# A change to a kernel

A Trainium2 kernel in raw Bass. Each change is traced through the code before it is run; then its result is given, and at the end why.

## The inputs

From the reference program:

~~~python
D_MODEL = 1024
BATCH = 1
SEQ = 1024
DEPTH = 1
D_MIX = D_MODEL
A_GROUPS = 8
A_GROUP_DIM = 64
A_WIDTH = A_GROUPS * A_GROUP_DIM
A_CONV = 3
DN_HEADS = 4
DN_HEAD_DIM = 128
DN_WIDTH = DN_HEADS * DN_HEAD_DIM
DN_CONV = 4
CHUNK = 64
D_FF = 2816
FF_CONV = 3
P_IN = 3 * A_WIDTH + 4 * DN_WIDTH + 2 * DN_HEADS
N_MOD = 6
EPS = 1e-6
kernel_name = "hybrid_shortconv_gdn_convffn_adaln"
_drawn_inputs = setup_inputs
def setup_inputs(seed: int = 0) -> dict:
    key = jax.random.key(seed)
    ks = jax.random.split(key, 20)
    f32 = jnp.float32
    def nrm(k, shape, s):
        return jax.random.normal(k, shape, f32) * s
    def gain(k, shape):
        return 1.0 + 0.02 * jax.random.normal(k, shape, f32)
    dt = jnp.exp(jax.random.uniform(ks[10], (DEPTH, DN_HEADS), f32, math.log(1e-3), math.log(1e-1)))
    return {
        'x': nrm(ks[0], (BATCH, SEQ, D_MODEL), 1.0),
        'c': nrm(ks[1], (BATCH, D_MODEL), 1.0),
        'ada_w': nrm(ks[2], (DEPTH, D_MODEL, N_MOD * D_MODEL), 0.5 * D_MODEL ** -0.5),
        'ada_b': nrm(ks[3], (DEPTH, N_MOD * D_MODEL), 0.02),
        'norm1_w': gain(ks[4], (DEPTH, D_MODEL)),
        'w_in': nrm(ks[5], (DEPTH, D_MODEL, P_IN), D_MODEL ** -0.5),
        'conv_a_w': nrm(ks[6], (DEPTH, A_CONV, A_WIDTH), A_CONV ** -0.5),
        'norm_a_w': gain(ks[7], (DEPTH, A_WIDTH)),
        'conv_qkv_w': nrm(ks[8], (DEPTH, DN_CONV, 3 * DN_WIDTH), DN_CONV ** -0.5),
        'a_log': jnp.log(jax.random.uniform(ks[9], (DEPTH, DN_HEADS), f32, 1.0, 16.0)),
        'dt_bias': dt + jnp.log(-jnp.expm1(-dt)),
        'norm_dn_w': gain(ks[11], (DEPTH, DN_HEAD_DIM)),
        'w_out': nrm(ks[12], (DEPTH, D_MIX, D_MODEL), D_MIX ** -0.5),
        'norm2_w': gain(ks[13], (DEPTH, D_MODEL)),
        'w_up': nrm(ks[14], (DEPTH, D_MODEL, 2 * D_FF), D_MODEL ** -0.5),
        'conv_ff_w': nrm(ks[15], (DEPTH, FF_CONV, 2 * D_FF), FF_CONV ** -0.5),
        'w_down': nrm(ks[16], (DEPTH, D_FF, D_MODEL), D_FF ** -0.5),
        'norm_f_w': gain(ks[17], (D_MODEL,)),
    }
def setup_inputs(seed=0):
    import zlib
    import numpy as np
    out = dict(_drawn_inputs(seed))
    spreads = {}
    factors = {'norm1_w': 6.676,
     'norm_a_w': 8.0,
     'a_log': 3.026,
     'norm_dn_w': 8.0,
     'norm2_w': 8.0,
     'norm_f_w': 2.887}
    for name, (base, spread) in spreads.items():
        noise = np.random.default_rng([zlib.crc32(name.encode()), seed]).standard_normal(out[name].shape)
        drawn = base * np.exp(spread * noise) if base else spread * noise
        out[name] = __import__('jax').numpy.asarray(drawn.astype(out[name].dtype))
    for name, factor in factors.items():
        out[name] = (out[name] * factor).astype(out[name].dtype)
    return out
~~~

## The kernel

This version passes the check below. Parts that the changes do not touch are left out, as marked.

~~~python
import math
from contextlib import ExitStack
import concourse.bass as bass
from concourse import mybir
F32 = mybir.dt.float32
F32R = mybir.dt.float32r
ALU = mybir.AluOpType
ACT = mybir.ActivationFunctionType
AX_X = mybir.AxisListType.X
P = 128
KIB = 1024
BANK = 512
def ds(start, n):
    return bass.ds(start, n)
def build_program(nc, x, c, ada_w, ada_b, norm1_w, w_in, conv_a_w, norm_a_w, conv_qkv_w, a_log,
                  dt_bias, norm_dn_w, w_out, norm2_w, w_up, conv_ff_w, w_down, norm_f_w, out):
    L, D = x.shape[1], x.shape[2]
# ... lines 18 to 20 left out
    NH = a_log.shape[1]
    KT = D // P
    TT = L // P
    AT = AW // P
    FT = DFF // P
    NMOD = ada_b.shape[1] // D
# ... lines 27 to 32 stand in the diff
        base = 16512 + 64
        def sb(name, offset, shape, dt=F32):
            return nc.alloc_sbuf_tensor_at(name, [P] + shape, dt, offset=offset)
# ... lines 36 to 38 left out
        o_w = base + 144 * KIB
# ... lines 40 to 42 left out
        k_t = sb("k_t", o_k, [NH, L])
# ... lines 44 to 46 left out
        cursor = [o_c]
# ... lines 48 to 53 left out
        ident = small("ident", [P])
        ones = small("ones", [P])
        causal = small("causal", [P])
# ... lines 57 to 63 stand in the diff
        col_a = small("col_a", [NA_ROWS])
# ... lines 65 to 81 left out
        beta = small("beta", [TT, NH])
# ... lines 83 to 88 stand in the diff
        rows_a = sb("rows_a", o_w + 24 * KIB, [P])
        rows_b = sb("rows_b", o_w + 24 * KIB + 512, [P])
# ... lines 91 to 114 left out
        pm_a = dn("pm_a", 3)
        pm_b = dn("pm_b", 4)
        lt = dn("lt", 5, 2)
        tm = dn("tm", 7, 2)
        um = dn("um", 9, 2)
# ... lines 120 to 124 left out
        rr = dn("rr", 20)
# ... lines 126 to 131 stand in the diff
                    sb("wo_split_6", o_w + 40 * KIB, [2, 2, D], F32R)]
        osq_room = sb("osq_room", o_w + 32 * KIB, [2, 2, BANK])
# ... lines 134 to 165 left out
        normf_row = sb("normf_row", base + 12 * KIB, [D])
        gate2_row = sb("gate2_row", base + 156 * KIB, [D])
# ... lines 168 to 173 stand in the diff
            return v if width is None else v.rearrange("p (q n) -> p q n", n=width)
        def sem(name):
            return ctx.enter_context(nc.semaphore(name))
        def sems(name, count):
            return [sem(f"{name}{n}") for n in range(count)]
        class s:
# ... lines 180 to 187 left out
            w_lo_done = sem("w_lo_done")
            ada_mm = sem("ada_mm")
# ... lines 190 to 193 left out
            ba_mm = sem("ba_mm")
            tile_mm = sem("tile_mm")
# ... lines 196 to 243 left out
            gates_ready = sem("gates_ready")
# ... lines 245 to 254 left out
            stat_ln = sem("stat_ln")
# ... lines 256 to 261 left out
            k_norm = sem("k_norm")
            conv_step = sem("conv_step")
# ... lines 264 to 267 left out
            dn_p_b = sem("dn_p_b")
# ... lines 269 to 271 left out
            dn_a = sem("dn_a")
# ... lines 273 to 277 left out
            dn_t1_copied = sem("dn_t1_copied")
# ... lines 279 to 285 stand in the diff
            ostat_ln = sem("ostat_ln")
# ... lines 287 to 295 left out
            rows_turned = sem("rows_turned")
# ... lines 297 to 312 stand in the diff
            dn_vn = sem("dn_vn")
# ... lines 314 to 319 left out
        def rows(ap):
# ... lines 321 to 335 left out
        UNITS = 2 * KT
        TH = TT // 2
# ... lines 338 to 342 left out
        def unit(store, part, u):
            half = u // KT
# ... lines 345 to 347 left out
        AX, AC, AB, K, Q, V, Z = range(7)
        NPOS = 7
        W_BASE = [2 * AW, AW, 0, 3 * AW + DNW, 3 * AW, 3 * AW + 2 * DNW, 3 * AW + 3 * DNW]
# ... lines 351 to 356 stand in the diff
        def use(pos, j):
            slot = W_SLOT[pos]
# ... lines 359 to 365 left out
        def slot_free(pos, j):
            before = [p for p in range(pos) if W_SLOT[p] == W_SLOT[pos]]
            if before:
# ... lines 369 to 381 stand in the diff
        def halves(ap, lev):
            b = 1 << lev
            return ap.rearrange("p h (a t n) -> p t (h a) n", t=2, n=b)
        def compact(ap, lev):
            return ap.rearrange("p (a n) -> p a n", n=1 << lev)
# ... lines 387 to 445 left out
        SUM_STEPS = 6
# ... lines 447 to 452 left out
        def _(sp):
# ... lines 454 to 480 left out
            def wait(sem, value):
                sp.wait_ge(sem, value)
                if not isinstance(value, int):
                    sp.sem_inc(s.sp_past_wait, 1)
# ... lines 485 to 511 left out
            sp.wait_ge(s.norm_lo_odd, UNITS // 2)
            sp.wait_ge(s.ba_mm, UNITS)
# ... lines 514 to 519 stand in the diff
                             allow_slow_non_contiguous=True).then_inc(s.rows_moved, 16)
            sp.wait_ge(s.tile_mm, NH * NPOS)
# ... lines 522 to 589 left out
        def _(pool):
            step = [0]
            def built(ins):
                step[0] += 1
                ins.then_inc(s.const_built, 1)
                pool.wait_ge(s.const_built, step[0])
# ... lines 596 to 646 left out
            def proj_round(j, last):
                for pos in range(1, NPOS):
                    proj_lo(pos, j)
                    for b in ADA_AFTER[pos - 1]:
                        ada_block(b, j)
                if not last:
                    proj_lo(AX, j + 1)
# ... lines 654 to 659 stand in the diff
# ... lines 660 to 673 left out
            def yb_lo(hd):
                pool.wait_ge(s.yb_hi, hd + 1)
                pool.tensor_tensor(h[:, :, 1, AT + hd, :], q_t[:, hd, :].rearrange("p (t n) -> p t n", n=P),
                                   h[:, :, 0, AT + hd, :].bitcast(F32), ALU.subtract).then_inc(s.yb_lo, 1)
# ... lines 678 to 694 stand in the diff
# ... lines 695 to 784 left out
        def _(act):
            def wait(sem, value):
                act.wait_ge(sem, value)
                if not isinstance(value, int):
                    act.sem_inc(s.act_past_wait, 1)
# ... lines 790 to 835 left out
            def proj_round(j, last):
                proj_hi(AC, j, j * NPOS)
                wait(s.tile_mm, j * NPOS + 1)
                act.activation(flat(a_t, j), bank(T_BANK[AX], 2), ACT.Copy).then_inc(s.ax_taken, 1)
                proj_hi(AB, j)
                wait(s.cx_ready, j + 1)
                tap(flat(a_t, j), cx[:, :], col_a, C_CA + 2 * AT + j, s.conv_tapped)
                proj_hi(K, j)
                wait(s.ya_raw, j + 1)
                wait(s.q_norm, j)
                squares_of(a_t, j, 0)
                proj_hi(Q, j, j * NPOS + 2)
                wait(s.tile_mm, j * NPOS + 4)
                tap(flat(k_t, j), bank(T_BANK[K], 2), col_b, C_QKV + 3 * 3 * NH + NH + j, s.conv_tapped)
                inverse_norm(3 * j, 1.0 / GROUP, None)
                proj_hi(V, j)
                wait(s.conv_step, 11 * j + 5)
                act.activation(flat(k_t, j), flat(k_t, j), ACT.Silu).then_inc(s.silu_done, 1)
                wait(s.silu_done, 3 * j + 1)
                wait(s.ya_norm, j + 1)
                squares_of(k_t, j, 1)
                wait(s.tile_mm, j * NPOS + 5)
                tap(flat(q_t, j), bank(T_BANK[Q], 2), col_b, C_QKV + 3 * 3 * NH + j, s.conv_tapped)
                proj_hi(Z, j)
                wait(s.conv_step, 11 * j + 8)
                act.activation(flat(q_t, j), flat(q_t, j), ACT.Silu).then_inc(s.silu_done, 1)
                wait(s.tile_mm, j * NPOS + 6)
                tap(flat(v_t, j), bank(T_BANK[V], 2), col_b, C_QKV + 3 * 3 * NH + 2 * NH + j, s.conv_tapped)
# ... lines 864 to 872 stand in the diff
                for half in range(2):
                    act.activation(flat(z_t, j)[:, half * BANK:(half + 1) * BANK], bank(T_BANK[Z] + half),
                                   ACT.Silu).then_inc(s.z_taken[half], 1)
                inverse_norm(3 * j + 2, 1.0, qscale_col)
# ... lines 877 to 882 left out
            def dn_step(n, slot, a, b, c):
# ... lines 884 to 938 left out
# ... lines 939 to 945 stand in the diff
            wait(s.dn_b, TT * B_STEPS)
# ... lines 947 to 1143 left out
        def _(dve):
# ... lines 1145 to 1166 left out
            for n in range(2, 4):
# ... lines 1168 to 1170 left out
                for k in range(1, KT):
# ... lines 1172 to 1178 stand in the diff
            dve.scalar_tensor_tensor(out=scale1[:, :], in0=mod[:, SC1:SC1 + KT], scalar=1.0,
# ... lines 1180 to 1182 left out
            for u in range(UNITS + 2):
# ... lines 1184 to 1194 left out
                if u >= 2 and u % 2:
                    v = u - 2
                    dve.wait_ge(s.norm_hi, v + 1)
                    dve.tensor_tensor(unit(h, 1, v), hf_unit(v), unit(h, 0, v).bitcast(F32),
                                      ALU.subtract).then_inc(s.norm_lo_odd, 1)
            for half in range(2):
# ... lines 1201 to 1207 stand in the diff
            dve.wait_ge(s.gate_rows_in, 32)
            dve.tensor_tensor(ba[:, :, NH:2 * NH], ba[:, :, NH:2 * NH],
                              gate_rows[:, 1:2, :].to_broadcast([P, TT, NH]), ALU.add).then_inc(s.gate_step, 1)
# ... lines 1211 to 1220 left out
            dve.scalar_tensor_tensor(out=g[:, :, :], in0=tmp_g[:, :, :], scalar=-1.0,
                                     in1=gate_rows[:, 0:1, :].to_broadcast([P, TT, NH]), op0=ALU.mult,
                                     op1=ALU.mult).then_inc(s.gate_step, 1)
# ... lines 1224 to 1230 stand in the diff
                dve.scalar_tensor_tensor(out=dst[:, lag:L], in0=src[:, 0:L - lag], scalar=weight,
                                         in1=dst[:, lag:L], op0=ALU.mult, op1=ALU.add).then_inc(done, 1)
            def conv4(j, dst, src, kind):
                col = C_QKV + kind * NH + j
                place = (1, 0, 2)[kind]
                steps = 11 * j + 2 + 3 * place
# ... lines 1237 to 1242 left out
            def squares_lo(store, j, n):
                dve.wait_ge(*((s.ya_raw, j + 1), (s.silu_done, 3 * j + 1), (s.silu_done, 3 * j + 2))[n])
                dve.wait_ge(*((s.q_norm, j), (s.ya_norm, j + 1), (s.k_norm, j + 1))[n])
                dve.tensor_tensor(sq[:, :], flat(store, j), flat(store, j), ALU.mult).then_inc(s.sq_raw, 1)
                dve.wait_ge(s.sq_raw, 3 * j + n + 1)
# ... lines 1248 to 1254 stand in the diff
                dve.wait_ge(s.conv_tapped, 4 * j + 1)
                conv_tap(flat(a_t, j), cx[:, :], col_a[:, ds(C_CA + AT + j, 1)], 1, s.conv_step)
                dve.wait_ge(s.conv_step, 11 * j + 1)
                conv_tap(flat(a_t, j), cx[:, :], col_a[:, ds(C_CA + j, 1)], 2, s.conv_step)
                dve.wait_ge(s.conv_step, 11 * j + 2)
                dve.wait_ge(s.tile_mm, j * NPOS + 3)
                dve.tensor_tensor(flat(a_t, j), bank(T_BANK[AB], 2), flat(a_t, j), ALU.mult).then_inc(s.ya_raw, 1)
                squares_lo(a_t, j, 0)
                conv4(j, flat(k_t, j), bank(T_BANK[K], 2), 1)
                dve.wait_ge(s.stat_rs, 3 * j + 1)
                dve.scalar_tensor_tensor(out=flat(a_t, j), in0=flat(a_t, j), scalar=col_a[:, ds(C_NA + j, 1)],
# ... lines 1266 to 1282 stand in the diff
                                     op1=ALU.mult).then_inc(s.mod_step, 1)
            def by_head(t):
                return t.unsqueeze(2).to_broadcast([P, NH, P])
            def chunk_cols(t, n):
# ... lines 1287 to 1319 stand in the diff
                    dve.wait_ge(s.dn_a, done + step)
                if b:
# ... lines 1322 to 1328 stand in the diff
                    after(A_SUM)
                    dve.tensor_tensor(dec[:, :, :], bank(0, 1, P), by_head(gc[:, :]), ALU.subtract).then_inc(s.dn_a, 1)
# ... lines 1331 to 1350 left out
                if a:
                    after(A_LT0)
                    dve.tensor_tensor(lt[:, slot, :, :], lt[:, slot, :, :], by_head(chunk_cols(beta, n)),
                                      ALU.mult).then_inc(s.dn_a, 1)
# ... lines 1355 to 1368 stand in the diff
                    dve.wait_ge(s.dn_kt, n + 1)
                    wait_reuse(dve, s.dn_o, n - 1)
                    dve.tensor_tensor(att[:, slot, :, :], bank(2, 1, P), dec[:, :, :], ALU.mult).then_inc(s.dn_a, 1)
# ... lines 1372 to 1379 left out
                if a:
                    dve.wait_ge(s.dn_kdec, n + 1)
                    wait_reuse(dve, s.dn_s, n - 1)
                    dve.tensor_tensor(kd[:, slot, :, :], bank(3, 1, P), by_head(kdec[:, :]),
# ... lines 1384 to 1399 stand in the diff
            dn_step(1, 1, True, True, False)
            with dve.Fori(0, TT // 2 - 1) as i:
# ... lines 1402 to 1581 left out
        def _(pe):
# ... lines 1583 to 1615 left out
            for blk in [4, 5, 6, 7, 0, 1, 2, 3, 8, 9, 10, 11, 12, 13, 14, 15]:
                n, cols = blk // 4, slice(blk % 4 * P, (blk % 4 + 1) * P)
# ... lines 1618 to 1623 left out
                for k in range(KT if n == 1 else 1):
# ... lines 1625 to 1631 stand in the diff
                    turn1(u + TURN_BANKS)
                beta_alpha(u)
            pe.wait_ge(s.ba_rows_ready, 2)
# ... lines 1635 to 1641 stand in the diff
# ... lines 1642 to 1645 left out
                for k in range(KT):
# ... lines 1647 to 1656 stand in the diff
                                      h_half(0, k, half), h_half(1, k, half)) for k in range(KT)])
                mm.then_inc(s.tile_mm, 1)
            def statistic(n, weights):
                pe.wait_ge(s.sq_ready, n + 1)
                pe.wait_ge(s.stat_ln, n)
                for half in range(2):
                    cols = slice(half * BANK, (half + 1) * BANK)
# ... lines 1664 to 1666 left out
            def ada_columns(j):
                pe.wait_ge(s.ada_summed, 8 * (j + 1))
                pe.wait_ge(s.mod_taken, j)
# ... lines 1670 to 1676 stand in the diff
                proj_tile(K, j, [(s.cx_ready, j + 1)] * 2)
                statistic(3 * j, group_ones_r)
# ... lines 1679 to 1691 stand in the diff
                if done is not None:
                    mm.then_inc(done, n)
            def level_p(lt_, tm_, p_bank, done):
                heads(bank(p_bank, 1, P), lt_, tm_, done)
            def level_t(lev, um_, pm, t_bank, done):
                first = lambda ap: ap.rearrange("p (a t n) -> p t a n", t=2, n=1 << lev)[:, 0, :, :]
                second = lambda ap: ap.rearrange("p (a t n) -> p t a n", t=2, n=1 << lev)[:, 1, :, :]
                half = P // 2
                dst = bank(t_bank)
                if lev < LEVELS - 1:
                    for hd in range(NH):
                        pe.matmul(dst[:, hd * half:(hd + 1) * half], um_[:, hd, :], first(pm[:, hd, :]),
                                  start=True, stop=True)
                for hd in range(NH):
                    mm = pe.matmul(dst[:, 2 * P + hd * half:2 * P + (hd + 1) * half], pm[:, hd, :],
                                   second(um_[:, hd, :]), start=True, stop=True)
                mm.then_inc(done, 1)
            def level_b(n, slot, index, part):
# ... lines 1710 to 1732 stand in the diff
                    wait_reuse(pe, s.dn_t1_copied, n)
# ... lines 1734 to 1747 left out
                if b:
# ... lines 1749 to 1755 stand in the diff
# ... lines 1756 to 1781 left out
                if c and not (isinstance(n, int) and n == TT + 1):
                    heads(bank(6, 1, P), kd[:, slot, :, :], vn, s.dn_s)
# ... lines 1784 to 1807 stand in the diff
                dn_step(2 * i + 3, 1, True, True, True)
            dn_step(TT, 0, False, True, True)
            dn_step(TT + 1, 1, False, False, True)
            def out_tile(n):
                group, half = n // (2 * TT), n % 2
                tt = n // 2 if group == 0 else ROWS2[n // 2 - TT]
                if n >= 4:
# ... lines 1815 to 1821 stand in the diff
# ... lines 1822 to 1824 left out
                dst = bank(n % 4)
                cols = slice(half * BANK, (half + 1) * BANK)
# ... lines 1827 to 1956 left out
~~~

## The check

Each version is built for the chip and then run in the instruction-level simulator with its race detector on. The run must end, and the outputs must be finite and agree with the reference within bounds. A version can fail by a data race, a semaphore race, a deadlock, NaN or inf, wrong values, a read of memory that it has not written, or a refusal by the build. The simulator fills memory that was never written with NaN and refuses most reads of bytes that still belong to an earlier tile.

## Change 1, to the kernel above

~~~diff
--- before.py
+++ after.py
@@ -27,6 +27,8 @@
     EPS = 1e-6
     GROUP = 64
     LEVELS = 7
+    SUB = 16
+    NB = P // SUB
     assert (L, D, AT, NH, DNW) == (1024, 1024, 4, 4, NH * P) and FT % 2 == 0
     ctx = ExitStack()
     with ctx:
@@ -57,7 +59,9 @@
         group_ones = small("group_ones", [P])
         ones_r = sb("ones_r", o_w + 52 * KIB, [P], F32R)
         group_ones_r = sb("group_ones_r", o_w + 52 * KIB + 4 * P, [P], F32R)
-        level_mask = sb("level_mask", o_w + 52 * KIB, [LEVELS, P])
+        B_LEVELS = list(range(int(math.log2(SUB)), LEVELS))
+        LB = len(B_LEVELS)
+        level_mask = sb("level_mask", o_w + 52 * KIB, [LB + 1, P])
         NA_ROWS = KT * 3 + NMOD * KT + AT + 1 + 3 * AT
         NB_ROWS = 4 * 3 * NH + 2 * FT
         NC_ROWS = 2 * 2 * FT
@@ -83,6 +87,10 @@
         neg_beta = small("neg_beta", [TT, NH])
         tmp_g = sb("tmp_g", o_w + 52 * KIB + 4 * LEVELS * P, [TT, NH])
         tmp_m = sb("tmp_m", o_w + 52 * KIB + 4 * LEVELS * P + 128, [TT, NH])
+        gate_by_head = sb("gate_by_head", cursor[0] - 4 * (TT * NH * 3 + 2 * NH + KT * 2 * NH + TT * 2 * NH),
+                       [2, NH * TT])
+        gate_lanes = sb("gate_lanes", cursor[0] - 4 * (TT * NH * 3 + 2 * NH + KT * 2 * NH), [2, 2, SUB])
+        gate_grid = sb("gate_grid", o_w + 54 * KIB, [2, P])
         gc = small("gc", [NH])
         kdec = small("kdec", [NH])
         cdec = small("cdec", [2, NH])
@@ -126,6 +134,13 @@
         vn = dn("vn", 21)
         st = dn("st", 22)
         vc = dn("vc", 23)
+        KK_ORDER = [0, 1, 3, 2]
+        kk_rows = [sb(f"kk_rows{hd}", o_w + o * KIB, [TT, P]) for hd, o in enumerate((16, 20, 32, 24))]
+        kk_lanes = sb("kk_lanes", o_w + 28 * KIB, [2, SUB, SUB])
+        lower_lanes = sb("lower_lanes", o_w + 30 * KIB, [2, SUB, SUB])
+        inv_lanes = sb("inv_lanes", o_w + 14 * KIB, [2, SUB, SUB])
+        sub_tmp = sb("sub_tmp", o_w + 12 * KIB, [2, SUB * SUB // 4])
+        inv_rows = sb("inv_rows", o_w + 54 * KIB, [NH, TT, SUB])
         h_room = sb("h_room", o_h, [TT, 2, 2, BANK])
         wo_split = [sb("wo_split_0", o_a, [2, 2, D], F32R), sb("wo_split_2", o_w, [2, 2, D], F32R),
                     sb("wo_split_4", o_w + 16 * KIB, [2, 2, D], F32R),
@@ -168,6 +183,9 @@
         junk = sb("junk", base + 124 * KIB, [D])
         act_dram = nc.dram_tensor("act_dram", [FT, P, L], F32).ap()
         gate_dram = nc.dram_tensor("gate_dram", [2, D], F32).ap()
+        grid_dram = nc.dram_tensor("grid_dram", [2, NH * TT, P], F32).ap()
+        kk_dram = nc.dram_tensor("kk_dram", [NH, TT, NB, SUB, SUB], F32).ap()
+        inv_dram = nc.dram_tensor("inv_dram", [NH, TT, NB, SUB, SUB], F32).ap()
         ps = ctx.enter_context(nc.psum_tensor("ps", [P, 8, BANK], F32))
         def bank(n, count=1, width=None):
             v = ps[:, n:n + count, :].rearrange("p b n -> p (b n)")
@@ -279,7 +297,11 @@
             dn_b = sem("dn_b")
             dn_v = sem("dn_v")
             dn_um_copied = sem("dn_um_copied")
-            dn_al = sem("dn_al")
+            dn_um = sem("dn_um")
+            kk_mm = sem("kk_mm")
+            kk_copied = sem("kk_copied")
+            diag_moved = sem("diag_moved")
+            lane_step = sem("lane_step")
             yb_rs_used = sem("yb_rs_used")
             osq_ready = sem("osq_ready")
             ostat_mm = sem("ostat_mm")
@@ -297,16 +319,12 @@
             norm_ms = sem("norm_ms")
             norm_xn = sem("norm_xn")
             ada_acc = sem("ada_acc")
-            ada_first_mm = sem("ada_first_mm")
             mod_step = sem("mod_step")
             ba_rows_ready = sem("ba_rows_ready")
-            ba_turned = sem("ba_turned")
             gate_step = sem("gate_step")
             sq_raw = sem("sq_raw")
             sq_ready = sem("sq_ready")
             mod_taken = sem("mod_taken")
-            dn_p_a = sem("dn_p_a")
-            dn_t_a = sem("dn_t_a")
             dn_t_b = sem("dn_t_b")
             dn_kk = sem("dn_kk")
             dn_s = sem("dn_s")
@@ -351,6 +369,7 @@
         W_SLOT = [0, 1, 2, 0, 1, 2, 1]
         USES = [W_SLOT.count(n) for n in range(WSLOTS)]
         T_BANK = [0, 2, 0, 2, 0, 2, 0]
+        KK_BANK = [4, 6, 4, 6]
         ADA_AFTER = {AX: [0], AC: [1], AB: [2], K: [3], Q: [4, 5], V: [6, 7]}
         def ada_columns_of(b):
             return ada_sum[:, b, :] if b < 6 else ada_raw[:, b % 2, 0, :]
@@ -369,13 +388,17 @@
                 return nth(before[-1], j)
             last = max(p for p in range(NPOS) if W_SLOT[p] == W_SLOT[pos])
             return nth(last, j) - NPOS if pos == AX else j * NPOS
-        A_LEVELS = [1]
-        B_LEVELS = list(range(2, LEVELS))
-        LA, LB = len(A_LEVELS), len(B_LEVELS)
-        (A_DIAG, A_SUM, A_DIFF, A_MIN, A_KDIFF, A_MASK, A_LT0, A_LT, A_M0, A_UM, A_ATT, A_KD,
-         A_CDEC) = range(1, 14)
+        (A_DIAG, A_SUM, A_DIFF, A_MIN, A_KDIFF, A_MASK, A_LT0, A_LT, A_ATT, A_KD, A_CDEC) = range(1, 12)
         A_STEPS = A_CDEC
         B_STEPS = 3 * LB - 1
+        (L_GRID, L_TAKEN, L_DIFF, L_MASKED, L_EXP, L_SCALED, L_CLEAR, L_IDENT, L_LOWER) = range(1, 10)
+        L_DONE = L_LOWER + 2 * (SUB - 1)
+        (M_GRID, M_GATES) = (16, 32)
+        M_KK_OUT = M_GATES + 16 * NH * NB
+        M_KK_IN = M_KK_OUT + 16
+        M_INV_OUT = M_KK_IN + 16
+        M_INV_FIRST = M_INV_OUT + 16
+        M_INV_REST = M_INV_FIRST + 16 * NH
         def wait_reuse(engine, sem, value):
             if not (isinstance(value, int) and value <= 0):
                 engine.wait_ge(sem, value)
@@ -514,6 +537,32 @@
             with sp.Fori(0, NH - 1) as j:
                 projection_loads(j, False)
             projection_loads(NH - 1, True)
+            sp.wait_ge(s.lane_step, L_TAKEN)
+            sp.dma_start(grid_dram.rearrange("a r n -> r a n"), gate_grid[0:NH * TT, :, :]).then_inc(s.diag_moved, 16)
+            sp.wait_ge(s.diag_moved, M_GRID)
+            sp.dma_start(gate_lanes[:, :, :, :], grid_dram.rearrange("a (m r) (b i) -> (r b) a m i", m=2, i=SUB)
+                         ).then_inc(s.diag_moved, 16)
+            sp.wait_ge(s.lane_step, L_DIFF)
+            for index, hd in enumerate(KK_ORDER):
+                sp.wait_ge(s.kk_copied, index + 1)
+                for b in range(NB):
+                    sp.dma_start(kk_dram[hd, :, b, :, :].rearrange("n r c -> r n c"),
+                                 kk_rows[hd][b * SUB:(b + 1) * SUB, :, b * SUB:(b + 1) * SUB]
+                                 ).then_inc(s.diag_moved, 16)
+            sp.wait_ge(s.diag_moved, M_KK_OUT)
+            sp.wait_ge(s.w_lo_done, NH * NPOS)
+            sp.dma_start(kk_lanes[:, :, :, :].rearrange("p m r c -> p m (r c)"),
+                         kk_dram.rearrange("(m h) n b r c -> (h n b) m (r c)", m=2)).then_inc(s.diag_moved, 16)
+            sp.wait_ge(s.lane_step, L_DONE)
+            sp.dma_start(inv_dram.rearrange("(m h) n b r c -> (h n b) m (r c)", m=2),
+                         inv_lanes[:, :, :, :].rearrange("p m r c -> p m (r c)")).then_inc(s.diag_moved, 16)
+            sp.wait_ge(s.diag_moved, M_INV_OUT)
+            inv_v = inv_dram.rearrange("h n b c i -> (b c) h n i")
+            sp.dma_start(inv_rows[:, :, 0, :], inv_v[:, :, 0, :]).then_inc(s.diag_moved, 16)
+            sp.wait_ge(s.diag_moved, M_INV_FIRST)
+            sp.wait_ge(s.dn_um, 1)
+            for hd in range(NH):
+                sp.dma_start(inv_rows[:, hd, 1:TT, :], inv_v[:, hd, 1:TT, :]).then_inc(s.diag_moved, 16)
             sp.wait_ge(s.mod_taken, NH)
             for n, column in enumerate((GT1, GT2)):
                 sp.dma_start(gate_dram[n].rearrange("(k p) -> p k", p=P), mod[:, column:column + KT],
@@ -654,6 +703,10 @@
             with pool.Fori(0, NH - 1) as j:
                 proj_round(j, False)
             proj_round(NH - 1, True)
+            pool.wait_ge(s.lane_step, L_DIFF)
+            pool.affine_select(out=lower_lanes[:, :, :, :], in_=lower_lanes[:, :, :, :], compare_op=ALU.is_ge,
+                               fill=-30000.0, base=-1, pattern=[[0, 2], [-1, SUB], [1, SUB]],
+                               channel_multiplier=0).then_inc(s.lane_step, 1)
             def dn_a(n, slot):
                 wait_reuse(pool, s.dn_r, n - 1)
                 pool.wait_ge(s.dn_egb, n + 1)
@@ -678,17 +731,23 @@
             pool.wait_ge(s.stat_mm, 3 * NH)
             pool.wait_ge(s.gates_ready, 1)
             built(pool.memset(level_mask[:, :, :], 0.0))
-            for lev in range(LEVELS):
+            for index, lev in enumerate(B_LEVELS):
                 b = 1 << lev
                 nb = P // (2 * b)
-                low = b if lev else 0
-                m = level_mask[:, lev, :].rearrange("p (a h n) -> p a h n", h=2, n=b)[:, :, 0 if lev else 1, :]
+                m = level_mask[:, index, :].rearrange("p (a h n) -> p a h n", h=2, n=b)[:, :, 0, :]
                 built(pool.memset(m, 1.0))
-                built(pool.affine_select(out=m, in_=m, compare_op=ALU.is_ge, fill=0.0, base=-low,
+                built(pool.affine_select(out=m, in_=m, compare_op=ALU.is_ge, fill=0.0, base=-b,
                                          pattern=[[-2 * b, nb], [0, b]], channel_multiplier=1))
-                built(pool.affine_select(out=m, in_=m, compare_op=ALU.is_ge, fill=0.0, base=low + b - 1,
+                built(pool.affine_select(out=m, in_=m, compare_op=ALU.is_ge, fill=0.0, base=2 * b - 1,
                                          pattern=[[2 * b, nb], [0, b]], channel_multiplier=-1))
+            m = level_mask[:, LB, :].rearrange("p (b n) -> p b n", n=SUB)
+            built(pool.memset(m, 1.0))
+            built(pool.affine_select(out=m, in_=m, compare_op=ALU.is_ge, fill=0.0, base=0,
+                                     pattern=[[-SUB, NB], [0, SUB]], channel_multiplier=1))
+            built(pool.affine_select(out=m, in_=m, compare_op=ALU.is_ge, fill=0.0, base=SUB - 1,
+                                     pattern=[[SUB, NB], [0, SUB]], channel_multiplier=-1))
             pool.sem_inc(s.masks_ready, 1)
+            pool.wait_ge(s.lane_step, L_DONE)
             dn_a(0, 0)
             dn_a(1, 1)
             ya_lo(0)
@@ -864,9 +923,17 @@
                 inverse_norm(3 * j + 1, 1.0, None)
                 if not last:
                     proj_hi(AX, j + 1)
+                else:
+                    for index, hd in enumerate(KK_ORDER):
+                        act.wait_ge(s.kk_mm, index + 1)
+                        act.activation(kk_rows[hd][:, :, :].rearrange("p t n -> p (t n)"),
+                                       bank(KK_BANK[index], 2), ACT.Copy).then_inc(s.kk_copied, 1)
                 wait(s.silu_done, 3 * j + 2)
                 wait(s.k_norm, j + 1)
                 squares_of(q_t, j, 2)
+                if last:
+                    act.wait_ge(s.lane_step, L_MASKED)
+                    act.activation(lower_lanes[:, :, :, :], lower_lanes[:, :, :, :], ACT.Exp).then_inc(s.lane_step, 1)
                 wait(s.conv_step, 11 * j + 11)
                 act.activation(flat(v_t, j), flat(v_t, j), ACT.Silu).then_inc(s.silu_done, 1)
                 wait(s.tile_mm, j * NPOS + 7)
@@ -939,7 +1006,6 @@
             wo_hi(1)
             dn_step(TT, 0, False, True, True)
             wait(s.dn_a, TT * A_STEPS)
-            wait(s.dn_al, TT * 3 * LA)
             wait(s.dn_kg, TT)
             wait(s.dn_qd, TT)
             wo_hi(2)
@@ -1172,7 +1238,7 @@
                     dve.wait_ge(s.ada_acc, (n - 2) * KT + k)
                     dve.scalar_tensor_tensor(out=a[:, 0, :], in0=a[:, k, :], scalar=c_act[:, k:k + 1],
                                              in1=a[:, 0, :], op0=ALU.mult, op1=ALU.add).then_inc(s.ada_acc, 1)
-            dve.wait_ge(s.ada_first_mm, 1)
+            dve.wait_ge(s.rows_turned, 2)
             dve.tensor_tensor(mod[:, 0:2 * KT], bank(1)[:, 0:2 * KT],
                               col_a[:, C_ADAB:C_ADAB + 2 * KT], ALU.add).then_inc(s.mod_step, 1)
             dve.wait_ge(s.mod_step, 1)
@@ -1201,7 +1267,7 @@
                 dve.wait_ge(s.ba_mm, (half + 1) * KT)
                 dve.tensor_copy(ba_rows[0:2 * NH, half * BANK:(half + 1) * BANK],
                                 bank(BA_BANK[half])[0:2 * NH, :]).then_inc(s.ba_rows_ready, 1)
-            dve.wait_ge(s.ba_turned, 1)
+            dve.wait_ge(s.ba_mm, UNITS + 1)
             dve.tensor_copy(ba[:, :, :], bank(BA_BANK[0])[:, 0:TT * 2 * NH].rearrange("p (t n) -> p t n", n=2 * NH)
                             ).then_inc(s.gate_step, 1)
             dve.wait_ge(s.gate_step, 1)
@@ -1224,7 +1290,12 @@
             dve.wait_ge(s.gate_step, 6)
             dve.tensor_scalar(neg_dn_w[:, :], col_a[:, C_DN:C_DN + 1], -1.0, None, ALU.mult).then_inc(s.gate_step, 1)
             dve.wait_ge(s.gate_step, 7)
-            dve.tensor_scalar(neg_beta[:, :, :], beta[:, :, :], -1.0, None, ALU.mult).then_inc(s.gates_ready, 1)
+            dve.tensor_scalar(neg_beta[:, :, :], beta[:, :, :], -1.0, None, ALU.mult).then_inc(s.gate_step, 1)
+            for n, t in enumerate((g, beta)):
+                dve.tensor_copy(gate_by_head[:, n, :].rearrange("p (h t) -> p h t", t=TT),
+                                t[:, :, :].rearrange("p t h -> p h t")).then_inc(s.gate_step, 1)
+            dve.wait_ge(s.gate_step, 10)
+            dve.sem_inc(s.gates_ready, 1)
             def flat(store, j):
                 return store[:, ds(j, 1), :].rearrange("p a n -> p (a n)")
             def conv_tap(dst, src, weight, lag, done):
@@ -1248,7 +1319,45 @@
                 dve.wait_ge(s.sq_hi_done, 3 * j + n + 1)
                 dve.tensor_tensor(sq_lo[:, :], sq[:, :], sq_hi[:, :].bitcast(F32),
                                   ALU.subtract).then_inc(s.sq_ready, 1)
-            def proj_round(j):
+            def lane_gates():
+                dve.wait_ge(s.diag_moved, M_GATES)
+                dve.wait_ge(s.w_lo_done, NH * NPOS)
+                gates = gate_lanes[:, 0, :, :]
+                dve.tensor_tensor(lower_lanes[:, :, :, :], gates.unsqueeze(2).to_broadcast([P, 2, SUB, SUB]),
+                                  gates.unsqueeze(3).to_broadcast([P, 2, SUB, SUB]),
+                                  ALU.subtract).then_inc(s.lane_step, 1)
+            def lane_beta():
+                dve.wait_ge(s.lane_step, L_EXP)
+                dve.tensor_tensor(lower_lanes[:, :, :, :], lower_lanes[:, :, :, :],
+                                  gate_lanes[:, 1, :, :].unsqueeze(3).to_broadcast([P, 2, SUB, SUB]),
+                                  ALU.mult).then_inc(s.lane_step, 1)
+                dve.wait_ge(s.lane_step, L_SCALED)
+                dve.wait_ge(s.tile_mm, NH * NPOS)
+                dve.memset(inv_lanes[:, :, :, :], 0.0).then_inc(s.lane_step, 1)
+                dve.wait_ge(s.lane_step, L_CLEAR)
+                dve.memset(inv_lanes[:, :, :, :].rearrange("p m r c -> p m (r c)")[:, :, ::SUB + 1],
+                           1.0).then_inc(s.lane_step, 1)
+            def lane_inverse():
+                dve.wait_ge(s.diag_moved, M_KK_IN)
+                dve.wait_ge(s.lane_step, L_IDENT)
+                dve.tensor_tensor(lower_lanes[:, :, :, :], lower_lanes[:, :, :, :], kk_lanes[:, :, :, :],
+                                  ALU.mult).then_inc(s.lane_step, 1)
+                for j in range(SUB - 1):
+                    done = L_LOWER + 2 * j
+                    rows, cols = SUB - 1 - j, j + 1
+                    tmp = sub_tmp[:, :, 0:rows * cols].rearrange("p m (c i) -> p m c i", i=rows)
+                    below = inv_lanes[:, :, 0:cols, j + 1:SUB]
+                    dve.wait_ge(s.lane_step, done)
+                    dve.tensor_tensor(tmp, inv_lanes[:, :, 0:cols, j:j + 1].to_broadcast([P, 2, cols, rows]),
+                                      lower_lanes[:, :, j:j + 1, j + 1:SUB].to_broadcast([P, 2, cols, rows]),
+                                      ALU.mult).then_inc(s.lane_step, 1)
+                    dve.wait_ge(s.lane_step, done + 1)
+                    dve.tensor_tensor(below, below, tmp, ALU.subtract).then_inc(s.lane_step, 1)
+            def proj_round(j, last):
+                if last:
+                    dve.wait_ge(s.lane_step, L_GRID)
+                    dve.tensor_copy(gate_grid[0:NH * TT, :, :].rearrange("p a n -> p (a n)"),
+                                    bank(7)[0:NH * TT, 0:2 * P]).then_inc(s.lane_step, 1)
                 dve.wait_ge(s.ax_taken, j + 1)
                 dve.wait_ge(s.tile_mm, j * NPOS + 2)
                 dve.tensor_tensor(cx[:, :], bank(T_BANK[AC], 2), flat(a_t, j), ALU.mult).then_inc(s.cx_ready, 1)
@@ -1266,17 +1375,23 @@
                                          in1=sq[:, :], op0=ALU.mult, op1=ALU.mult).then_inc(s.ya_norm, 1)
                 squares_lo(k_t, j, 1)
                 conv4(j, flat(q_t, j), bank(T_BANK[Q], 2), 0)
+                if last:
+                    lane_gates()
                 conv4(j, flat(v_t, j), bank(T_BANK[V], 2), 2)
                 dve.wait_ge(s.stat_rs, 3 * j + 2)
                 dve.tensor_tensor(flat(k_t, j), flat(k_t, j), sq[:, :], ALU.mult).then_inc(s.k_norm, 1)
                 squares_lo(q_t, j, 2)
+                if last:
+                    lane_beta()
+                    lane_inverse()
                 dve.wait_ge(s.ada_mm, j + 1)
                 dve.tensor_tensor(mod[:, ds(GT1 + j * 8, 8)], bank(6)[:, 0:8],
                                   col_a[:, ds(C_ADAB + GT1 + j * 8, 8)], ALU.add).then_inc(s.mod_taken, 1)
                 dve.wait_ge(s.stat_rs, 3 * j + 3)
                 dve.tensor_tensor(flat(q_t, j), flat(q_t, j), sq[:, :], ALU.mult).then_inc(s.q_norm, 1)
-            with dve.Fori(0, NH) as j:
-                proj_round(j)
+            with dve.Fori(0, NH - 1) as j:
+                proj_round(j, False)
+            proj_round(NH - 1, True)
             dve.wait_ge(s.mod_taken, NH)
             dve.scalar_tensor_tensor(out=scale2[:, :], in0=mod[:, SC2:SC2 + KT], scalar=1.0,
                                      in1=col_a[:, C_N2:C_N2 + KT], op0=ALU.add,
@@ -1287,33 +1402,33 @@
                 return t[:, ds(n, 1), :].rearrange("p a h -> p (a h)")
             def all_heads(t):
                 return t[:, :].unsqueeze(1).to_broadcast([P, NH, P])
-            def level(lev, n, index, count, slot, pm, p_bank, t_bank, p_mm, t_mm, sem, steps, part):
-                mm_count = n * count + index + 1
-                done = n * steps + 3 * index
+            def level_b(n, slot, index, part):
+                lev, mm_count, done = B_LEVELS[index], n * LB + index + 1, n * B_STEPS + 3 * index
                 if part == "P":
-                    dve.wait_ge(p_mm, mm_count)
-                    if sem is s.dn_al and index == 0:
-                        dve.wait_ge(s.dn_a, n * A_STEPS + A_UM)
-                    dve.tensor_tensor(pm[:, :, :], bank(p_bank, 1, P),
-                                      level_mask[:, lev:lev + 1, :].to_broadcast([P, NH, P]),
-                                      ALU.mult).then_inc(sem, 1)
+                    dve.wait_ge(s.dn_p_b, mm_count)
+                    dve.tensor_tensor(pm_b[:, :, :], bank(4, 1, P),
+                                      level_mask[:, index:index + 1, :].to_broadcast([P, NH, P]),
+                                      ALU.mult).then_inc(s.dn_b, 1)
                     return
-                dve.wait_ge(t_mm, mm_count)
+                dve.wait_ge(s.dn_t_b, mm_count)
                 u = halves(um[:, slot, :, :], lev)[:, 1, :, :]
-                u_update = compact(bank(t_bank)[:, 2 * P:4 * P], lev)
+                u_update = compact(bank(5)[:, 2 * P:4 * P], lev)
                 if lev < LEVELS - 1:
                     tt = halves(tm[:, slot, :, :], lev)[:, 0, :, :]
-                    dve.tensor_tensor(tt, tt, compact(bank(t_bank)[:, 0:2 * P], lev),
-                                      ALU.subtract).then_inc(sem, 1)
-                    dve.tensor_tensor(u, u, u_update, ALU.subtract).then_inc(sem, 1)
+                    dve.tensor_tensor(tt, tt, compact(bank(5)[:, 0:2 * P], lev), ALU.subtract).then_inc(s.dn_b, 1)
+                    dve.tensor_tensor(u, u, u_update, ALU.subtract).then_inc(s.dn_b, 1)
                 else:
                     wait_reuse(dve, s.dn_v, n)
                     dve.tensor_tensor(halves(um_done[:, :, :], lev)[:, 1, :, :], u, u_update,
-                                      ALU.subtract).then_inc(sem, 1)
-            def level_a(n, slot, index, part):
-                level(A_LEVELS[index], n, index, LA, slot, pm_a, 1, 3, s.dn_p_a, s.dn_t_a, s.dn_al, 3 * LA, part)
-            def level_b(n, slot, index, part):
-                level(B_LEVELS[index], n, index, LB, slot, pm_b, 4, 5, s.dn_p_b, s.dn_t_b, s.dn_b, B_STEPS, part)
+                                      ALU.subtract).then_inc(s.dn_b, 1)
+            def spread(n, slot):
+                dve.wait_ge(s.diag_moved, M_INV_FIRST if isinstance(n, int) and n == 0 else M_INV_REST)
+                wait_reuse(dve, s.dn_t_b, LB * (n - 1))
+                wait_reuse(dve, s.dn_um_copied, n - 1)
+                dve.tensor_tensor(um[:, slot, :, :].rearrange("p h (b i) -> p h b i", i=SUB),
+                                  inv_rows[:, :, ds(n, 1), :].to_broadcast([P, NH, NB, SUB]),
+                                  level_mask[:, LB:LB + 1, :].rearrange("p a (b i) -> p a b i", i=SUB)
+                                  .to_broadcast([P, NH, NB, SUB]), ALU.mult).then_inc(s.dn_um, 1)
             def dn_step(n, slot, a, b, c):
                 done = n * A_STEPS
                 def after(step):
@@ -1322,7 +1437,6 @@
                     level_b(n - 1, 1 - slot, 0, "P")
                 if a:
                     dve.wait_ge(s.dn_egb, n + 1)
-                    wait_reuse(dve, s.dn_t_a, LA * n)
                     dve.tensor_tensor(pm_a[:, :, :], bank(0, 1, P), all_heads(ident), ALU.mult).then_inc(s.dn_a, 1)
                     after(A_DIAG)
                     dve.tensor_reduce(gc[:, :], pm_a[:, :, :], AX_X, ALU.add).then_inc(s.dn_a, 1)
@@ -1355,14 +1469,8 @@
                 if b:
                     level_b(n - 1, 1 - slot, 1, "T")
                 if a:
-                    after(A_LT)
-                    dve.tensor_tensor(pm_a[:, :, :], lt[:, slot, :, :],
-                                      level_mask[:, 0:1, :].to_broadcast([P, NH, P]), ALU.mult).then_inc(s.dn_a, 1)
-                    after(A_M0)
-                    wait_reuse(dve, s.dn_t_b, LB * (n - 1))
-                    wait_reuse(dve, s.dn_um_copied, n - 1)
-                    dve.tensor_tensor(um[:, slot, :, :], all_heads(ident), pm_a[:, :, :],
-                                      ALU.subtract).then_inc(s.dn_a, 1)
+                    if not (isinstance(n, int) and n == 0):
+                        spread(n, slot)
                 if b:
                     level_b(n - 1, 1 - slot, 2, "P")
                 if a:
@@ -1384,16 +1492,10 @@
                                       ALU.mult).then_inc(s.dn_a, 1)
                     wait_reuse(dve, s.dn_st, NH * n)
                     dve.tensor_copy(cdec[:, slot, :], egb[:, :, P - 1]).then_inc(s.dn_a, 1)
-                for index in range(3, max(LB, 3 + LA)):
-                    if b and index < LB:
-                        level_b(n - 1, 1 - slot, index, "P")
-                    if a and index - 3 < LA:
-                        level_a(n, slot, index - 3, "P")
-                    if b and index < LB:
-                        level_b(n - 1, 1 - slot, index, "T")
-                    if a and index - 3 < LA:
-                        level_a(n, slot, index - 3, "T")
+                if a and isinstance(n, int) and n == 0:
+                    spread(n, slot)
             dve.wait_ge(s.tile_mm, NH * NPOS)
+            dve.wait_ge(s.ada_mm, NH)
             dve.memset(st[:, :, :], 0.0).then_inc(s.dn_st, NH)
             dve.wait_ge(s.masks_ready, 1)
             dn_step(0, 0, True, False, False)
@@ -1625,7 +1727,7 @@
                     mm = pe.matmul(bank(1)[:, blk:blk + 1], ada_first[n][:, k, cols],
                                    c_act[:, k:k + 1] if n == 1 else ones[:, 0:1],
                                    start=(k == 0), stop=(n != 1 or k == KT - 1))
-            mm.then_inc(s.ada_first_mm, 1)
+            mm.then_inc(s.rows_turned, 1)
             pe.wait_ge(s.w_ba_in, 16)
             for u in range(UNITS):
                 if u + TURN_BANKS < UNITS:
@@ -1635,7 +1737,7 @@
             for tt in range(TT):
                 mm = pe.transpose(bank(BA_BANK[0])[:, tt * 2 * NH:(tt + 1) * 2 * NH],
                                   ba_rows[0:2 * NH, tt * P:(tt + 1) * P], ident[0:2 * NH, 0:2 * NH])
-            mm.then_inc(s.ba_turned, 1)
+            mm.then_inc(s.ba_mm, 1)
             def turn2(n):
                 pe.wait_ge(s.norm_xn, N2 + n + 1)
                 if n >= 2:
@@ -1647,10 +1749,30 @@
                     mm = pe.transpose(bank(turned_bank(n), 2, P)[:, k, :],
                                       xn2[:, n % 2, k * P:(k + 1) * P], ident[:, :])
                 mm.then_inc(s.norm_turned, 1)
-            def proj_tile(pos, j, free):
+            def kk_blocks(index):
+                hd = KK_ORDER[index]
+                pe.wait_ge(s.k_norm, hd + 1)
+                if index < 2:
+                    pe.wait_ge(s.stat_ln, 3 * NH - 1)
+                    pe.wait_ge(s.mod_taken, NH - 1)
+                    pe.wait_ge(s.lane_step, L_TAKEN)
+                else:
+                    pe.wait_ge(s.kk_copied, index - 1)
+                dst = bank(KK_BANK[index], 2, P)
+                for n in range(TT):
+                    keys = k_t[:, hd, n * P:(n + 1) * P]
+                    mm = pe.matmul(dst[:, n, :], keys, keys, start=True, stop=True)
+                mm.then_inc(s.kk_mm, 1)
+            def gate_rows_turned():
+                pe.wait_ge(s.gates_ready, 1)
+                pe.matmul(bank(7)[0:NH * TT, 0:P], gate_by_head[:, 0, :], causal[:, :], start=True, stop=True)
+                pe.transpose(bank(7)[0:NH * TT, P:2 * P], gate_by_head[:, 1, :], ident[:, :]).then_inc(s.lane_step, 1)
+            def proj_tile(pos, j, free, between=None):
                 slot = W_SLOT[pos]
                 pe.wait_ge(s.w_lo_done, nth(pos, j))
                 for half in range(2):
+                    if half and between is not None:
+                        between()
                     pe.wait_ge(*free[half])
                     mm = three_pass(bank(T_BANK[pos] + half),
                                     [(w_split[:, slot, 0, k, :], w_split[:, slot, 1, k, :],
@@ -1670,7 +1792,12 @@
                 for b in range(8):
                     mm = pe.matmul(bank(6)[:, b:b + 1], ada_columns_of(b), ones[:, 0:1], start=True, stop=True)
                 mm.then_inc(s.ada_mm, 1)
-            def proj_round(j):
+            def all_kk_blocks():
+                for index in range(NH):
+                    kk_blocks(index)
+            def proj_round(j, last):
+                if last:
+                    gate_rows_turned()
                 proj_tile(AX, j, [(s.z_taken[0], j), (s.z_taken[1], j)])
                 proj_tile(AC, j, [(s.conv_step, 11 * j)] * 2)
                 proj_tile(AB, j, [(s.ax_taken, j + 1)] * 2)
@@ -1679,13 +1806,16 @@
                 proj_tile(Q, j, [(s.ya_raw, j + 1)] * 2)
                 proj_tile(V, j, [(s.conv_step, 11 * j + 5)] * 2)
                 statistic(3 * j + 1, ones_r)
-                proj_tile(Z, j, [(s.conv_step, 11 * j + 8)] * 2)
+                proj_tile(Z, j, [(s.conv_step, 11 * j + 8)] * 2, all_kk_blocks if last else None)
+                if last:
+                    pe.wait_ge(s.kk_copied, NH)
                 statistic(3 * j + 2, ones_r)
                 ada_columns(j)
             pe.wait_ge(s.norm_lo, LO2)
             pe.wait_ge(s.norm_lo_odd, UNITS // 2)
-            with pe.Fori(0, NH) as j:
-                proj_round(j)
+            with pe.Fori(0, NH - 1) as j:
+                proj_round(j, False)
+            proj_round(NH - 1, True)
             def heads(dst, a, b, done=None, n=1):
                 for hd in range(NH):
                     mm = pe.matmul(dst[:, hd, :], a[:, hd, :], b[:, hd, :], start=True, stop=True)
@@ -1710,23 +1840,13 @@
                 done = n * B_STEPS + 3 * index
                 if part == "P":
                     if index == 0:
-                        pe.wait_ge(s.dn_al, (n + 1) * 3 * LA)
+                        pe.wait_ge(s.dn_t1_copied, n + 1)
+                        pe.wait_ge(s.dn_a, n * A_STEPS + A_LT)
                     wait_reuse(pe, s.dn_b, done)
                     level_p(lt[:, slot, :, :], tm[:, slot, :, :], 4, s.dn_p_b)
                 else:
                     pe.wait_ge(s.dn_b, done + 1)
                     level_t(B_LEVELS[index], um[:, slot, :, :], pm_b, 5, s.dn_t_b)
-            def level_a(n, slot, index, part):
-                done = n * 3 * LA + 3 * index
-                if part == "P":
-                    pe.wait_ge(s.dn_t1_copied, n + 1)
-                    pe.wait_ge(s.dn_a, n * A_STEPS + A_KD)
-                    if index:
-                        pe.wait_ge(s.dn_al, done)
-                    level_p(lt[:, slot, :, :], tm[:, slot, :, :], 1, s.dn_p_a)
-                else:
-                    pe.wait_ge(s.dn_al, done + 1)
-                    level_t(A_LEVELS[index], um[:, slot, :, :], pm_a, 3, s.dn_t_a)
             def dn_step(n, slot, a, b, c):
                 if a:
                     pe.wait_ge(s.dn_gb, n + 1)
@@ -1749,7 +1869,7 @@
                     level_b(n - 1, 1 - slot, 0, "T")
                 if a:
                     pe.wait_ge(s.dn_kc, n + 1)
-                    wait_reuse(pe, s.dn_al, n * 3 * LA)
+                    wait_reuse(pe, s.dn_a, (n - 1) * A_STEPS + A_LT0)
                     heads(bank(1, 1, P), kc, kc, s.dn_kk)
                 if b:
                     level_b(n - 1, 1 - slot, 1, "P")
@@ -1784,24 +1904,16 @@
                 if b:
                     level_b(n - 1, 1 - slot, 2, "T")
                 if a:
-                    pe.wait_ge(s.dn_a, n * A_STEPS + A_UM)
+                    pe.wait_ge(s.dn_um, n + 1)
+                    pe.wait_ge(s.dn_a, n * A_STEPS + A_KDIFF)
                     for hd in range(NH):
                         mm = pe.transpose(bank(0, 1, P)[:, hd, :], um[:, slot, hd, :], ident[:, :])
                     mm.then_inc(s.dn_t1, 1)
-                for index in range(3, max(LB, 3 + LA)):
-                    if b and index < LB:
-                        level_b(n - 1, 1 - slot, index, "P")
-                    if a and index - 3 < LA:
-                        level_a(n, slot, index - 3, "P")
-                    if b and index < LB:
-                        level_b(n - 1, 1 - slot, index, "T")
-                    if a and index - 3 < LA:
-                        level_a(n, slot, index - 3, "T")
             pe.wait_ge(s.z_taken[1], NH)
             pe.wait_ge(s.conv_step, 11 * NH)
+            dn_step(0, 0, True, False, False)
             pe.wait_ge(s.stat_ln, 3 * NH)
             pe.wait_ge(s.mod_taken, NH)
-            dn_step(0, 0, True, False, False)
             dn_step(1, 1, True, True, False)
             with pe.Fori(0, TT // 2 - 1) as i:
                 dn_step(2 * i + 2, 0, True, True, True)
@@ -1815,7 +1927,6 @@
                     pe.wait_ge(s.x2_out, n - 3)
                 if n == 0:
                     pe.wait_ge(s.dn_a, TT * A_STEPS)
-                    pe.wait_ge(s.dn_al, TT * 3 * LA)
                     pe.wait_ge(s.wo_lo, 4)
                     pe.wait_ge(s.ya_lo, AT)
                 if n == 2 * TT:
~~~

### Trace

1. Hunks in order.
- Constants: SUB=16, NB=8; B_LEVELS=[4,5,6], LB=3; `level_mask` becomes [4,128] at o_w+52K.
- New buffers: gate_by_head and gate_lanes laid over older small tiles; gate_grid and inv_rows at 54K; kk_rows at 16, 20, 32 and 24K; kk_lanes 28K, lower_lanes 30K, inv_lanes 14K, sub_tmp 12K; three DRAM scratches.
- Semaphores: dn_al, dn_p_a, dn_t_a, ada_first_mm and ba_turned go; dn_um, kk_mm, kk_copied, diag_moved and lane_step come. A-step names are renumbered to 11.
- SP: grid, diagonal-block and inverse DMAs. Pool: lane mask, new level masks, wait L_DONE. ACT: bank copies and Exp.
- DVE: gate copies, lane inverse, `spread`. PE: gate turn in bank 7, kk blocks in banks 4 to 7, level A removed, dn_step(0) moved above two waits.

2. lane_step. PE transpose gives 1, DVE grid copy 2, DVE difference 3, Pool select 4, ACT Exp 5, beta 6, clear 7, identity 8, lower 9, then 15 pairs: L_DONE = 9+30 = 39. Each producer waits for the previous value or a value that implies it: `lane_gates` waits diag_moved 32, which SP issues only after L_TAKEN. One writer at a time; no wait can be met by another increment.

3. diag_moved. 16, 32, then 32 block DMAs: 32+512 = 544 = M_KK_OUT; 560, 576, 592, and 656 after four more. The Trainium skill's DMA page warns that an intermediate count proves nothing with several DMAs in flight. Every wait here is for the full sum so far: the block DMAs start after L_DIFF, which follows DVE's wait for 32, and the last four start after `sp.wait_ge(s.dn_um, 1)`, which follows DVE's wait for 592. Clean.

4. Does the last projection round deadlock? PE issues Z half 0, then kk block 0 (waits k_norm 1, stat_ln 11, mod_taken 3, L_TAKEN); index 2 needs k_norm 4 and kk_copied 1. k_norm 4 needs stat_rs 11, from the statistic issued before Z. DVE reaches it after lane_gates (SP grid transfers, w_lo_done 28) and conv4 of v, whose tap ACT issues before its kk copies. The Z split on ACT precedes the q Silu, so w_lo_done 28 is reachable. ACT copies the four blocks, then squares q; DVE's squares_lo needs that. Pool masks after L_DIFF, ACT exponentiates, DVE waits tile_mm 28, which needs only conv_step 41. SP's M_KK_IN needs kk_copied 4. No cycle.

5. SBUF overlays. kk_rows 0 and 1 at 16 to 24K would be split slot 2 if each split slot is 8K; its last user V precedes the kk matmuls on PE, and matmuls complete in order by the Trainium skill's TensorE page. lower_lanes and kk_lanes wait w_lo_done 28; inv_lanes and sub_tmp wait `dve.wait_ge(s.tile_mm, NH * NPOS)`, the end of Z. The raw slot addresses are left out, so 24K and 32K cannot be fully confirmed; the order [0,1,3,2] fits slots freed by K and V.

6. gate_by_head sits 232 words below the cursor and is 64 words, as large as ba; gate_lanes is 64 words, at 168 below, as large as a KT*2NH tile. beta and neg_beta are the last allocations, consistent with ba, w_ba, gate_rows, g, beta, neg_beta. Their declarations are partly left out. ba is dead by gate_step 7; the weights are dead at ba_mm UNITS. neg_beta and the two copies take gate_step to 9, 10 and 11, so `dve.wait_ge(s.gate_step, 10)`, which precedes the gates_ready increment, covers the copy of g; the copy of beta is covered by the later DVE increments that PE waits for in the earlier rounds, such as cx_ready.

7. 54K region: level_mask ends at 52K+2048 = 54K. gate_grid takes 54 to 55K, tmp_g starts at 55.5K. inv_rows takes 4*8*16*4 = 2048 bytes to 56K; written after M_INV_OUT, when gate_grid and the tmp tiles are dead. The tile after 56K is left out. ones_r under level_mask is last read by statistic 11; Pool waits stat_mm 12.

8. PSUM. Bank 7 holds rows 0:32, 256 columns; the two start flags there touch disjoint columns and nothing accumulates. Banks 6 and 7 are reused after mod_taken 3 and L_TAKEN, 4 and 5 after stat_ln 11; statistic 11 and the ada columns follow `pe.wait_ge(s.kk_copied, NH)`. Each kk block is 8*128 columns over two banks, each matmul 128 wide inside one bank.

9. Algebra. lower_lanes[x,y] = g[y]-g[x], kept for y-x-1>=0, Exp, times beta[x]. The dn code has dec[p,f] = bank0[f]-gc[p] and beta on the partition p: the same orientation. At j=0 tmp is 1x15 and rows below 0 subtract inv[c,0]*L[0,i]; at j=7 it is 8*8 = 64, exactly sub_tmp; at j=14 rows=1, cols=15. This is forward substitution, stored [c,i], the transposed inverse, as um was (`all_heads(ident)` minus an upper entry at level 0). The DRAM order (h n b) with m=h//2 matches the grid's (m r)(b i) with r=(h%2)*8+t. inv_rows partition is (b c) and mask LB keeps 16b<=p<=16b+15.

10. Could free dimensions be illegal? [P,2,16,16] and [P,4,8,16] are three free dimensions, fitting the 3-D patterns of the Vector operand page if partition is counted apart. The stride-17 memset hits 0..255, 16 elements. The fill -30000 gives 0 after Exp, so no inf.

11. Suspicion: bank 1 reuse waits only A_LT0, while the beta multiply follows. `after(A_LT0)` precedes the beta multiply, so that multiply is step A_LT=8 and the kk read is step 7. The wait covers it. Similarly the um transpose into bank 0 waits A_KDIFF=5, past DIAG and DIFF; the egb read precedes DIAG through `dn_egb`.

12. Levels. B_STEPS = 8; index 2 starts at 8n+6, P gives 7, final gives 8. PE level 0 P waits dn_t1_copied n+1 and A_LT, replacing dn_al. spread for n=2 waits dn_t_b 3 and dn_um_copied 1, chunk 0's readers. The final level now falls at index 2 and waits dn_v n; PE's c matmuls stand before its 2 T, so that value precedes it. DVE's 2 T line is left out, but PE's relative order is unchanged.

13. dn_step(0) on PE. It waits dn_um before the transpose; DVE calls spread last for n=0, after att and kd, whose PE parts stand earlier. Its visible banks are 0 to 3, and stat and ada use 4 to 6, so moving it above stat_ln 12 and mod_taken 4 is harmless. tm slot 0, if at 14K, is written after dn_t1, hence after M_INV_OUT. Pool waits L_DONE before its first tiles.

14. `dve.wait_ge(s.rows_turned, 2)` needs exactly one earlier increment, which is left out; ba_mm UNITS+1 = 17 follows 16 units and SP's wait for 16 is met in order.

15. No printed line fails. The riskiest accesses are the lane tiles over live weight slots, closed by the w_lo_done and tile_mm waits, and the um handover, closed by dn_um and M_INV_FIRST. What remains is in left-out addresses and the rows_turned count. The forecast is a pass.

Verdict before the run: it passes the check (chance of passing: 77 in 100).

### Result

The version passed the check. It also gave the right result on a Trainium2 chip.

## Why change 1 passed

A near version failed with a semaphore race:

~~~text
SemaphoreRace: SP (I-422) increments semaphore 221:diag_moved from 32 to 48 and is not ordered after DVE (I-3946)'s wait for it >= 32, which can be met by SP (I-420) (incremented it to 32) and also by this update: on hardware the wait may pass after either.
~~~

From that version to this one:

~~~diff
--- before.py
+++ after.py
@@ -543,4 +543,5 @@
             sp.dma_start(gate_lanes[:, :, :, :], grid_dram.rearrange("a (m r) (b i) -> (r b) a m i", m=2, i=SUB)
                          ).then_inc(s.diag_moved, 16)
+            sp.wait_ge(s.lane_step, L_DIFF)
             for index, hd in enumerate(KK_ORDER):
                 sp.wait_ge(s.kk_copied, index + 1)
@@ -560,4 +561,5 @@
             sp.dma_start(inv_rows[:, :, 0, :], inv_v[:, :, 0, :]).then_inc(s.diag_moved, 16)
             sp.wait_ge(s.diag_moved, M_INV_FIRST)
+            sp.wait_ge(s.dn_um, 1)
             for hd in range(NH):
                 sp.dma_start(inv_rows[:, hd, 1:TT, :], inv_v[:, hd, 1:TT, :]).then_inc(s.diag_moved, 16)
@@ -747,5 +749,4 @@
             pool.sem_inc(s.masks_ready, 1)
             pool.wait_ge(s.lane_step, L_DONE)
-            pool.wait_ge(s.diag_moved, M_KK_OUT)
             dn_a(0, 0)
             dn_a(1, 1)
~~~

The most fragile place is the single counter `diag_moved`, shared by several DMAs. DVE's `lane_gates` waits for `M_GATES` = 32 before reading `gate_lanes`. In the near version SP went straight from that load to the block DMAs, held only by `kk_copied`, whose first two values do not need DVE to have passed its wait. The message names this pair: SP (I-422) raises `diag_moved` from 32 to 48, unordered with DVE (I-3946)'s wait for 32.

The rule is in the message, and the Trainium skill's DMA page gives the danger: increments of two DMAs in flight can together fill a count before the first has landed. Here `gate_lanes` could be read too early; that is likely on a chip, not run.

`sp.wait_ge(s.lane_step, L_DIFF)` closes it: value 3 comes from the DVE subtraction issued after that wait. `sp.wait_ge(s.dn_um, 1)` orders the last four DMAs after DVE's wait for `M_INV_FIRST` = 592 in the same way, though that wait did not need it. Pool's wait for `M_KK_OUT` = 544 is removed; it was redundant, because Pool keeps `pool.wait_ge(s.lane_step, L_DONE)`, which stood before it and follows DVE's wait for 560. The wait for `M_INV_FIRST` was not a further race: SP itself waits for 592 before it issues the last four DMAs, so their increments come after those that DVE's wait counts.

The trace in hindsight. Step 3 decided it: it found both ordering waits and recounted 32, 544, 560, 576, 592 and 656 correctly. Step 4 is false in saying tile_mm 28 "needs only conv_step 41": the last Z tile runs `all_kk_blocks` before its second half, so 28 also needs `k_norm` 4 and `kk_copied` 2. Both are reachable, so its conclusion of no cycle stands. Steps 5, 6, 7, 12, 13 and 14 rested partly on left-out lines: slot addresses, tile declarations, the neighbour after 56K, the `tm` address and the `rows_turned` count. The passing run settles these for this kernel, and the chip run gave the right result.

To carry over. When several DMAs raise one counting semaphore and another engine waits for an intermediate value, check that the next DMA's issue is ordered after the increments that the wait counts, for example by waiting for the same full count first, or after that engine has passed its wait, for example by waiting on what it does next.
